# A change to a kernel

A Trainium2 kernel in raw Bass. Each change is traced through the code before it is run; then its result is given, and at the end why.

## The inputs

From the reference program:

~~~python
D_MODEL = 1024
BATCH = 1
SEQ = 1024
DEPTH = 1
MIX_WIDTH = D_MODEL
SB_HEADS = 8
SB_HEAD_DIM = 64
SB_WIDTH = SB_HEADS * SB_HEAD_DIM
SB_SCALE = SB_HEAD_DIM ** -0.5
MLA_HEADS = 4
QK_NOPE = 128
QK_ROPE = 64
V_DIM = 128
Q_LORA = 256
KV_LORA = 128
MLA_WIDTH = MLA_HEADS * V_DIM
MLA_SCALE = (QK_NOPE + QK_ROPE) ** -0.5
ROPE_BASE = 10000.0
IN_COLS = 3 * SB_WIDTH + Q_LORA + KV_LORA + QK_ROPE
D_FF = 4 * D_MODEL
BLOCK_Q = 128
NORM_EPS = 1e-6
_first_inputs = first_inputs
_narrow_inputs = first_inputs
MEM_LEN = 256
BRANCH_WIDTH = 512
N_BRANCHES = 5
GDN_HEADS = 4
GDN_HEAD_DIM = 128
GDN_CONV = 4
GDN_CHUNK = 64
CONF_WIDTH = 31
SWA_Q_HEADS = 8
SWA_KV_HEADS = 2
SWA_HEAD_DIM = 64
WINDOW = 128
REL_BUCKETS = 32
REL_MAX_DIST = 128
LRU_BLOCKS = 8
LRU_BLOCK_W = BRANCH_WIDTH // LRU_BLOCKS
LRU_CONV = 4
LRU_C = 8.0
XATTN_HEADS = 4
XATTN_HEAD_DIM = BRANCH_WIDTH // XATTN_HEADS
IN_COLS_2 = sum(SPLIT_SIZES)
_first_inputs_2 = second_inputs
def setup_inputs(seed=0):
    out = dict(first_inputs(seed))
    for name, value in second_inputs(seed + 1).items():
        if name != "x":
            out[name + "_2"] = value
    return out
def setup_inputs(seed=0):
    import zlib
    import numpy as np
    out = dict(_drawn_inputs(seed))
    spreads = {}
    factors = {'g_pre_2': 3.256,
     'g_post_2': 6.338,
     'b_in_2': 7.649,
     'a_log_2': 3.627,
     'a_dt_bias_2': 2.75,
     'a_norm_g_2': 26.596,
     'b_dw_b_2': 2.77,
     'b_ln_g_2': 29.917,
     'b_ln_b_2': 32.864,
     'c_sinks_2': 200.0,
     'rel_bias_2': 200.0,
     'd_conv_b_2': 62.376,
     'd_w_a_2': 64.0,
     'd_b_a_2': 64.0,
     'd_w_x_2': 64.0,
     'd_b_x_2': 42.896,
     'd_lambda_2': 56.408,
     'g_mem_2': 4.809,
     'd_conv_w_2': 8.0}
    for name, (base, spread) in spreads.items():
        noise = np.random.default_rng([zlib.crc32(name.encode()), seed]).standard_normal(out[name].shape)
        drawn = base * np.exp(spread * noise) if base else spread * noise
        out[name] = __import__('jax').numpy.asarray(drawn.astype(out[name].dtype))
    for name, factor in factors.items():
        out[name] = (out[name] * factor).astype(out[name].dtype)
    return out
~~~

## The kernel

This version passes the check below. Parts that the changes do not touch are left out, as marked.

~~~python
from collections import namedtuple
from contextlib import ExitStack, contextmanager
from math import pi
import numpy as np
import concourse.bass as bass
from concourse import mybir
F32 = mybir.dt.float32
I32 = mybir.dt.int32
F32R = mybir.dt.float32r
ALU = mybir.AluOpType
ACT = mybir.ActivationFunctionType
AX = mybir.AxisListType
P = 128
S = 1024
NB = S // P
D = 1024
DC = D // P
HALF = 512
QUARTER = S // 4
F_FF = 4 * D
SB_H, SB_D = 8, 64
MLA_H, NOPE, ROPE = 4, 128, 64
MLA_SCALE = float((NOPE + ROPE) ** -0.5)
Q_LORA, KV_LORA = 256, 128
MEM = 256
BW = 512
# ... lines 27 to 32 left out
C_ID = 0
# ... lines 34 to 37 left out
C_NGE = C_NONE + P
C_NCAUSAL = C_NGE + P
# ... lines 40 to 43 left out
C_LVL = C_QS + 8
# ... lines 45 to 60 left out
    half = ROPE // 2
# ... lines 62 to 81 left out
A_CONST = 0
A_PAR = A_CONST + C_W + -C_W % 8
A_SMALL = A_PAR + PAR_W + -PAR_W % 8
A_RES = A_SMALL + 80
A_SPLIT = A_RES + DC * S
A_WORK = A_SPLIT + 2 * DC * S
A_Y = A_WORK + 6 * S
# ... lines 89 to 92 left out
        self.hi, self.lo = hi, lo
    def __getitem__(self, key):
        return Split(self.hi[key], self.lo[key])
class Mem:
    def __init__(self, nc):
        self.nc = nc
        self.base = nc.sbuf_base + (-nc.sbuf_base) % 32
        self.ps = nc.alloc_psum_tensor("psum", [P, 8, HALF], F32)[:, :, :]
# ... lines 101 to 110 left out
        self.weights = Split(self.at("w_hi", A_WORK + 2 * S, F32R, 2, S), self.at("w_lo", A_WORK + 4 * S, F32R, 2, S))
    def at(self, name, column, dtype, *shape):
        t = self.nc.alloc_sbuf_tensor_at(f"{name}_{self.nc.next_id()}", [P] + list(shape), dtype,
                                         offset=self.base + 4 * column)
        return t[(slice(None),) * (len(shape) + 1)]
    def c(self, at, w=P):
        return self.const[:, at:at + w]
    def p(self, name, k=0, w=1):
        at = PAR[name][0] + k
# ... lines 120 to 138 left out
    at = nc.next_id()
# ... lines 140 to 145 left out
    pe.matmul(out, w.hi, x.hi, start=first, stop=False)
    pe.matmul(out, w.hi, x.lo, start=False, stop=False)
    return pe.matmul(out, w.lo, x.hi, start=False, stop=last)
def halves(v):
    return [v[:, h * HALF:(h + 1) * HALF] for h in range(2)]
# ... lines 151 to 159 left out
def woven(*lanes):
    due = [[next(lane), n, lane] for n, lane in enumerate(lanes)]
    while due:
        turn = min(due, key=lambda entry: (entry[0], entry[1]))
        at = next(turn[2], None)
        if at is None:
            due.remove(turn)
        else:
            turn[0] = at
class Rounds:
# ... lines 170 to 174 left out
        self.at = [start]
# ... lines 176 to 188 left out
    def steps(self, u):
        _, g, kb, c0 = self.rounds[u]
# ... lines 191 to 227 left out
def first_block(nc, m, d):
# ... lines 229 to 231 left out
    slots = [("in1", j) for j in range(N_IN1)] + [("qn", 0), ("qr", 0), ("kv", 0)]
    N_FRONT = len(slots)
# ... lines 234 to 236 left out
    N = 32
    def unit_at(j, h):
        return units.index((j, h))
    def latent_unit(n):
        return (("qn", n // 2, n % 2), ("qr", n // 2 - 4, n % 2), ("kn", n // 2 - 8, n % 2), ("vm", n - 24, 0))[n // 8]
# ... lines 242 to 244 left out
    qr = m.at("q_rope", A_RES, F32, 4, S)
    vm = m.at("v_latent", A_RES + 4 * S, F32, NB, BW)
    xn = m.split
    m.clear(top=A_SPLIT, end=A_WORK)
    normed_at = m.top
# ... lines 250 to 255 stand in the diff
        return kn_parts[h // 2][:, h % 2]
    m.clear(top=A_Y, end=A_T)
    sq, total, plain = m.take(2, HALF), m.take(2, HALF), m.take(2, HALF)
# ... lines 259 to 262 left out
    q, k, v = m.take(2, S), m.take(2, S), m.take(2, NB, P)
    soft, run, aw = m.take(3, 2, HALF), m.take(2, 2, HALF), m.take(2, 2, HALF)
    so_three = m.take(3, S)
    ao = Split(m.at("attended_hi", A_Y, F32R, DC, S), m.at("attended_lo", A_Y + DC * S, F32R, DC, S))
    m.clear(top=A_T)
    so_last, vt = m.take(S), m.take(S)
    T = MLA_H * NB
    rows_order = list(range(NB))
    def row_of(t):
        return rows_order[t // MLA_H]
    small = m.take(3, T)
    osum, first_sum, peak, gains = m.take(HALF), m.take(HALF), m.take(T, 2), m.take(DC)
    dg = m.at("diagonals", A_CONST + C_LVL + -C_LVL % 8, F32, 2, P)
    sums = (first_sum, osum)
    osq = [halves(vt)[h] for h in range(2)]
    nm, rs, ri = (small[:, j] for j in range(3))
    so = [so_three[:, j] for j in range(3)] + [so_last]
    mo = [kv_parts[0], kv_parts[1], mo_last, tab[:, 0]]
    lsq = [res[:, 0], res[:, 1]]
    lroot = res[:, 2]
    z_ps = [m.ps[:, 2 * s:2 * s + 2, :] for s in range(2)]
# ... lines 284 to 289 stand in the diff
    U, per_pair = plan.n, plan.per_pair
    T_LOW = pace(len(units)) + 2.0
# ... lines 292 to 303 stand in the diff
        return pace(unit_at(FRONT.index(("v", i)), 1) + 1) + 8.0
    hidden = Split(m.at("hidden_hi", A_Y, F32R, DC, S), m.at("hidden_lo", A_Y + DC * S, F32R, DC, S))
    square = m.at("hidden_plain", A_Y + DC * S, F32, DC, S)
    scaled_x = m.at("normed_plain", A_SPLIT + DC * S, F32, DC, S)
    resid = m.res
    tmp = m.at("relu", A_T + S, F32, 2, HALF)
    squares = m.at("squares", A_T, F32, 2, HALF)
# ... lines 311 to 314 left out
    n_ps, a_ps, b_ps = m.ps[:, 6], m.ps[:, 6], m.ps[:, 7]
    first_up = ff.index("up", 0, 0)
    last_down = (FF_PARTS - 1) * DC
    RING, TICK = 6, 5.5
    stream = Pace((0, step_at[T] + 1.0), (len(ff.units), step_at[T] + 1.0 + TICK * len(ff.units)))
# ... lines 320 to 329 left out
    with phase(nc, "params_in", "levels_in", "x_a", "x_b", "x_c", "x_d", "pos_in", "reduced", "sines", "signed", "tables_out",
# ... lines 331 to 361 left out
        def slot_due(n):
            if n - 2 < N_IN1:
                return pace(max(unit_at(n - 2, 0), unit_at(n - 2, 1)) + 1)
            if n - 2 < N_FRONT:
                return gemm_at + gemm_pace * {0: 8, 1: 16, 2: 32}[n - 2 - N_IN1]
            return stream(ff.done_at[n - 2 - N_FRONT])
# ... lines 368 to 373 left out
        def _(sp):
            def inputs():
# ... lines 376 to 380 left out
                for h in range(2):
                    yield -8.0 + 3.0 * h
                    cut = slice(h * HALF, (h + 1) * HALF)
# ... lines 384 to 398 left out
            def weights():
                for n, (kind, j) in enumerate(slots):
# ... lines 401 to 403 left out
                    to = raw[:, n % 2]
# ... lines 405 to 417 left out
            def stick():
                for i in range(SB_H // 2):
                    yield max(pair_ready(i) + 3.0, plan.at[(i - 1) * per_pair + 1] if i >= 2 else 0.0)
                    for what in ("q", "k"):
                        r = turn(FRONT.index((what, i)))
                        sp.wait_ge(stored[r % 3], 16 * (stores_before(r) + 1))
                    sp.wait_ge(v_out, 16 * (i + 1))
                    if i >= 2:
                        sp.wait_ge(av_done, (i - 1) * per_pair)
                    to = staged[i % 2]
                    sp.dma_start(q[:, i % 2], d["in1"][i]).then_inc(to, 16)
                    sp.dma_start(k[:, i % 2], d["in1"][i + SB_H // 2]).then_inc(to, 16)
                    sp.dma_start(v[:, i % 2], d["v_sb"][i]).then_inc(to, 16)
# ... lines 431 to 446 left out
            def residual():
                for h in range(2):
                    cut = slice(h * HALF, (h + 1) * HALF)
# ... lines 450 to 460 left out
            def spill():
                for h in range(2):
                    cut = slice(h * HALF, (h + 1) * HALF)
# ... lines 464 to 471 left out
        def _(pe):
            def norm():
                for j in range(DC):
                    yield t_norm1[0] - 6.0 + j
                    if j == 0:
                        pe.wait_ge(params_in, 32)
                    pe.wait_ge(squared, j + 1)
                    pe.matmul(l_ps, m.c(C_ONE), sq[:, j % 2], start=j == 0, stop=j == DC - 1).then_inc(gathered, 1)
                yield t_norm1[1] + 2.0
                pe.wait_ge(added, DC - 1)
                pe.wait_ge(logged, 1)
                pe.matmul(l_ps, m.c(C_ONE), total[:, 1], start=True, stop=True).then_inc(summed, 1)
            def gemm():
                for n, (j, h) in enumerate(units):
                    for kk in range(DC):
# ... lines 487 to 496 left out
                        cut = slice(kk * P, (kk + 1) * P)
# ... lines 498 to 517 left out
            def stick():
                for u in range(U + 2):
                    if u < U:
                        yield plan.time(u, 0.0)
                        scores_of(u)
                    if 1 <= u <= U:
                        yield plan.time(u, 0.05)
                        sums_of(u - 1)
                    if u >= 2:
                        yield plan.time(u, 0.1)
                        values_of(u - 2)
            def scores_of(u):
                i, g, kb, c0 = plan.rounds[u]
# ... lines 531 to 535 left out
                for e in range(2):
                    rows = slice(64 * e, 64 * e + 64)
                    mm = pe.matmul(z_ps[u % 2][:, e, c0:HALF], k[rows, s, kb * P:(kb + 1) * P],
                                   q[rows, s, g * HALF + c0:(g + 1) * HALF], start=True, stop=True, skip_group_check=True)
                if kb >= 4 * g:
                    for e in range(2):
                        mm = pe.matmul(z_ps[u % 2][:, e, c0:c0 + P], m.c(C_ID), m.c(C_NGE), start=False, stop=True,
                                       skip_group_check=True)
                mm.then_inc(z_done, 1)
            def sums_of(u):
                i, g, kb, c0 = plan.rounds[u]
                pe.wait_ge(sp_ready, u + 1)
                for e in range(2):
                    mm = pe.matmul(z_ps[u % 2][:, e, c0:HALF], m.c(C_NGEQ), soft[:, u % 3, e, c0:HALF], start=False, stop=True,
                                   skip_group_check=True)
# ... lines 551 to 557 left out
            def values_of(u):
                i, g, kb, c0 = plan.rounds[u]
# ... lines 560 to 566 left out
            def latent():
# ... lines 568 to 579 left out
                for n in range(N):
# ... lines 581 to 591 left out
                    if n >= 3:
                        pe.wait_ge(kept, n - 2)
                    out = m.ps[:, 5 + n % 3]
                    if kind in ("qn", "qr"):
                        for c in range(2):
                            at = slice((2 * j + c) * P, (2 * j + c + 1) * P)
                            hi, lo, source = ws.hi[:, s, at], ws.lo[:, s, at], normed[:, c]
                            pe.matmul(out, hi, halves(source.hi)[h], start=c == 0, stop=False)
                            pe.matmul(out, hi, halves(source.lo)[h], start=False, stop=False)
                            mm = pe.matmul(out, lo, halves(source.hi)[h], start=False, stop=c == 1)
                    elif kind == "kn":
                        at, source = slice(j * P, (j + 1) * P), normed[:, 2]
                        pe.matmul(out, ws.hi[:, s, at], halves(source.hi)[h], start=True, stop=False)
                        pe.matmul(out, ws.hi[:, s, at], halves(source.lo)[h], start=False, stop=False)
                        mm = pe.matmul(out, ws.lo[:, s, at], halves(source.hi)[h], start=False, stop=True)
# ... lines 607 to 655 stand in the diff
                    pe.wait_ge(out_added, 3 * n + 3)
                    if n == 0:
                        pe.wait_ge(o_kept, 2 * SB_H // 2)
                    if n >= 1:
                        pe.wait_ge(out_logged, n)
                    pe.matmul(out_ps(n), m.c(C_ONE), osum, start=True, stop=True).then_inc(out_summed, 1)
            def feed_units():
                for n, (kind, j, h, slot) in enumerate(ff.units):
                    source = {"o": ao, "up": xn, "down": hidden}[kind]
                    bank = m.ps[:, n % RING]
                    for kk in range(DC):
                        yield stream(n + kk / DC)
                        if kk == 0:
# ... lines 669 to 674 stand in the diff
                            if n == 5:
                                pe.wait_ge(t_low, T)
                            if n == DC:
                                pe.wait_ge(out_lo, 16)
# ... lines 679 to 690 left out
                        cut = slice(kk * P, (kk + 1) * P)
# ... lines 692 to 722 left out
        def _(act):
# ... lines 724 to 730 left out
            def norm():
                for h in range(2):
                    for j in range(DC):
                        yield t_norm1[h] - 8.0 + j
                        act.wait_ge(x_in[2 * h + j // 4], 16)
                        n = h * DC + j
                        if n >= DC + 2:
                            act.wait_ge(added, max(j - 2, 1))
                        elif n >= 2:
                            act.wait_ge(gathered, n - 1)
                        act.activation(sq[:, n % 2], halves(x[:, j])[h], ACT.Square).then_inc(squared, 1)
            def norm_roots():
                for h in range(2):
# ... lines 744 to 748 left out
                    act.activation(total[:, h], l_ps, ACT.Ln, bias=m.c(C_EPS, 1), scale=1.0 / D).then_inc(logged, 1)
                    act.wait_ge(logged, h + 1)
                    act.activation(total[:, h], total[:, h], ACT.Exp, scale=-0.5).then_inc(rooted, 1)
                    for j in range(DC):
                        yield t_norm1[h] + 6.0 + 1.2 * j
                        act.wait_ge(scaled, h * DC + j + 1)
                        act.activation(halves(xn.hi[:, j])[h], plain[:, j % 2], ACT.Copy).then_inc(hi_done, 1)
            def high(n):
# ... lines 757 to 766 stand in the diff
                    yield max(pace(n + 1) + 0.2, t_norm1[0] + 15.0 + 0.1 * n)
                    kind, i = FRONT[j]
                    act.wait_ge(unit_done, n + 1)
                    if n in (0, 2):
                        act.wait_ge(scaled, DC * (h + 1))
                    if kind == "low" and i < 3:
                        act.activation(halves(low[:, i])[h], gp[n % 2], ACT.Copy).then_inc(unit_kept, 1)
# ... lines 774 to 783 left out
                    act.activation(halves(res[:, r % 3])[h], gp[n % 2], ACT.Copy,
                                   scale=float(SB_D ** -0.5) if kind == "q" else 1.0).then_inc(unit_kept, 1)
# ... lines 786 to 799 left out
            def stick():
# ... lines 801 to 817 left out
            def latent():
# ... lines 819 to 841 left out
                act.activation(lroot, s_ps, ACT.Ln, bias=m.c(C_EPS, 1), scale=1.0 / KV_LORA).then_inc(lat_logged, 1)
                act.wait_ge(lat_logged, 2)
                act.activation(lroot, lroot, ACT.Exp, scale=-0.5).then_inc(lat_rooted, 1)
                yield T_LOW + 19.0
                act.wait_ge(lat_scaled, 3)
                act.activation(normed.hi[:, 2], low[:, 2], ACT.Copy).then_inc(lat_hi, 1)
                for n in range(N):
                    yield gemm_at + n * gemm_pace + 1.8
                    kind, j, h = latent_unit(n)
                    act.wait_ge(product_done, n + 1)
                    if n == 8:
                        act.wait_ge(lat_lo, 3)
                        act.wait_ge(k_rope, 1)
                    if n == 16:
                        act.wait_ge(product_done, 16)
                    if kind == "qn":
                        to = halves(qn[:, j])[h]
                    elif kind == "qr":
                        to = halves(qr[:, j])[h]
                    elif kind == "kn":
                        to = halves(kn(j))[h]
# ... lines 863 to 882 stand in the diff
                    for j in range(4):
                        yield t_out[n] + 0.7 * j
                        if kind == "sb":
                            act.wait_ge(o_kept, 2 * j + half + 1)
                        else:
                            act.wait_ge(l_kept, T // 2 * (n - 1))
# ... lines 889 to 892 left out
                        act.activation(osq[j % 2], halves(source[j])[half], ACT.Square).then_inc(out_squared, 1)
                    yield t_out[n] + 4.6
                    act.wait_ge(out_summed, n + 1)
                    act.activation(osum, out_ps(n), ACT.Ln, bias=m.c(C_EPS, 1), scale=1.0 / BW).then_inc(out_logged, 1)
                    act.wait_ge(out_logged, n + 1)
                    act.activation(osum, osum, ACT.Exp, scale=-0.5).then_inc(out_rooted, 1)
                    for j in range(4):
                        yield t_out[n] + 7.0 + 0.8 * j
                        act.wait_ge(out_scaled, 4 * n + j + 1)
                        if n == 0 and j == 0:
                            act.wait_ge(av_done, U)
                        act.activation(halves(ao.hi[:, 4 * (kind == "mla") + j])[half], halves(source[j])[half], ACT.Copy).then_inc(out_hi, 1)
# ... lines 905 to 949 left out
            def last_roots():
                for h in range(2):
# ... lines 952 to 960 left out
                    act.activation(both_roots, root, ACT.Exp, scale=-1.0).then_inc(fin_inverse, 1)
                    act.wait_ge(fin_inverse, h + 1)
                    act.activation(root, root, ACT.Exp, scale=-0.5).then_inc(fin_rooted, 1)
                    yield d_end[h] + 7.8
                    act.wait_ge(pre_sum, h + 1)
                    act.activation(both_roots, both_roots, ACT.Ln, bias=m.c(C_EPS, 1), scale=1.0 / D).then_inc(pre_logged, 1)
                    act.wait_ge(pre_logged, h + 1)
                    act.activation(both_roots, both_roots, ACT.Exp, scale=-0.5).then_inc(pre_rooted, 1)
                    for j in range(DC):
                        yield d_end[h] + 10.8 + calm[h] * j
                        act.wait_ge(u_scaled, h * DC + j + 1)
                        act.activation(halves(xn.hi[:, j])[h], halves(scaled_x[:, j])[h], ACT.Copy).then_inc(u_hi, 1)
            woven(norm(), norm_roots(), tables(), stick(), latent(), outputs(), values(), gemm(), hidden_units(), mlp_sums(), mlp_roots(), last_sums(), last_roots(), weights())
        @block.gpsimd
        def _(pool):
            def norm():
                for h in range(2):
                    for j in range(1, DC, 2):
                        yield t_norm1[h] + 6.7 + 1.2 * j
                        pool.wait_ge(hi_done, h * DC + j + 1)
                        pool.tensor_tensor(halves(xn.lo[:, j])[h], plain[:, j % 2], halves(xn.hi[:, j])[h].bitcast(F32),
# ... lines 982 to 991 stand in the diff
                    if plan.steps(u) == 0:
                        continue
                    yield plan.time(u, 0.75)
                    i, g, kb, c0 = plan.rounds[u]
# ... lines 996 to 999 left out
                    if plan.begins(u):
                        pool.tensor_copy(new[:, :, c0:HALF], part[:, :, c0:HALF]).then_inc(sum_ready, 1)
                        continue
                    c1 = plan.rounds[u - 1][3]
                    pool.wait_ge(sum_ready, plan.sums(u - 1))
# ... lines 1005 to 1010 stand in the diff
                        yield o_end[h] + 6.7 + 1.1 * j
                        pool.wait_ge(mlp_hi, h * DC + j + 1)
                        pool.tensor_tensor(halves(xn.lo[:, j])[h], halves(scaled_x[:, j])[h], halves(xn.hi[:, j])[h].bitcast(F32),
                                           ALU.subtract).then_inc(mlp_odd, 1)
                for h in range(2):
                    for j in range(1, DC, 2):
                        yield d_end[h] + 11.5 + calm[h] * j
# ... lines 1018 to 1024 stand in the diff
                count = 0
                def step(ins):
# ... lines 1027 to 1037 left out
                for j, shift in enumerate((0.25, 0.0)):
# ... lines 1039 to 1052 left out
            def norm():
                for j in range(1, DC):
                    yield t_norm1[1] - 7.0 + j
                    dve.wait_ge(squared, DC + j + 1)
                    if j >= 2:
                        dve.wait_ge(added, j - 1)
                    dve.tensor_tensor(total[:, 1], sq[:, 0] if j == 1 else total[:, 1], sq[:, j % 2], ALU.add).then_inc(added, 1)
# ... lines 1060 to 1077 left out
            def stick():
                for u in range(U):
                    i, g, kb, c0 = plan.rounds[u]
# ... lines 1081 to 1095 left out
            def keep(u):
                i, g, kb, c0 = plan.rounds[u]
                dve.wait_ge(av_done, u + 1)
                dve.tensor_copy(so[i][:, g * HALF:(g + 1) * HALF], o_ps).then_inc(o_kept, 1)
            def latent():
# ... lines 1101 to 1109 left out
                dve.tensor_tensor(kr, kr, low[:, 4], ALU.add).then_inc(k_rope, 1)
# ... lines 1111 to 1115 left out
                for c in range(2):
                    dve.wait_ge(lat_hi, c + 1)
                    dve.tensor_tensor(normed.lo[:, c], low[:, c], normed.hi[:, c].bitcast(F32), ALU.subtract).then_inc(lat_lo, 1)
# ... lines 1119 to 1123 left out
                dve.tensor_tensor(normed.lo[:, 2], low[:, 2], normed.hi[:, 2].bitcast(F32), ALU.subtract).then_inc(lat_lo, 1)
                yield gemm_at + 16 * gemm_pace + 2.0
                dve.wait_ge(kept, 16)
                for j in range(2):
                    dve.tensor_tensor(qr[:, j], qr[:, j], tab[:, 0], ALU.mult).then_inc(q_turned, 1)
                    dve.tensor_tensor(qr[:, 2 + j], qr[:, 2 + j], tab[:, 1], ALU.mult).then_inc(q_turned, 1)
                yield gemm_at + 22 * gemm_pace
# ... lines 1131 to 1174 stand in the diff
                    for j in range(1, 4):
                        yield t_out[n] + 0.7 * j + 0.8
                        dve.wait_ge(out_squared, 4 * n + j + 1)
                        if j >= 2:
                            dve.wait_ge(out_added, 3 * n + j - 1)
                        elif n >= 1:
                            dve.wait_ge(out_scaled, 4 * n)
                        dve.tensor_tensor(osum, osq[0] if j == 1 else osum, osq[j % 2], ALU.add).then_inc(out_added, 1)
                    for j in range(4):
                        yield t_out[n] + 6.2 + 0.8 * j
# ... lines 1185 to 1198 stand in the diff
                for n, (kind, j, h, _) in enumerate(ff.units):
                    if kind == "up":
                        continue
# ... lines 1202 to 1206 left out
                    dve.tensor_tensor(part, m.ps[:, n % RING], part, ALU.add).then_inc(joined, 1)
            def hidden_units():
                for n, (kind, j, h, _) in enumerate(ff.units):
# ... lines 1210 to 1218 left out
                    dve.tensor_tensor(halves(hidden.lo[:, j % DC])[h], part, halves(hidden.hi[:, j % DC])[h].bitcast(F32),
                                      ALU.subtract).then_inc(h_lo, 1)
# ... lines 1221 to 1284 left out
def wide(column):
    return column.unsqueeze(2).to_broadcast([P, 4, P])
# ... lines 1287 to 1320 left out
    def index(self, kind, tile, half=1):
# ... lines 1322 to 1377 left out
    rows = m.take(2, 3, BW)
    at, attn, qd, inv_t = m.take(2, BW), m.take(2, BW), m.take(2, BW), m.take(2, BW)
# ... lines 1380 to 1383 left out
    bias, mem_k, mem_v = m.take(8, 2 * P), m.take(BT, MEM), m.take(MEM // P, BW)
    wq, wk, wv, wvt = m.take(2, BT, P), m.take(2, 2, 2 * P), m.take(2, 2 * P), m.take(2, 2, P)
    sc, pt, wy = m.take(2, 4, 2 * P), m.take(2, 2, BW), m.take(2, BW)
    mx, nm, rs, ri, dk, es = (m.take(2, 4) for _ in range(6))
    cy, csq, croot = m.take(BT, S), m.take(2, S), m.take(S)
    gp = [m.ps[:, n] for n in range(2)]
    pb, ib, sb = [m.ps[:, n] for n in (2, 3)], [m.ps[:, n] for n in (4, 5)], [m.ps[:, n] for n in (6, 7)]
# ... lines 1391 to 1395 left out
    U = 3 * NB
# ... lines 1397 to 1454 left out
            def weights():
                for n, (kind, j) in enumerate(st.slots):
                    yield pace(max(st.done_at[n - 2], 0)) if n >= 2 else -10.0 + n
                    if n >= 2:
                        sp.wait_ge(w_lo, n - 1)
                    to = raw[:, n % 2]
                    if kind == "in2":
                        sp.dma_start(to, d["w_in2"][j]).then_inc(landed[n % 2], 16)
                    else:
                        sp.dma_start(to, d["w_gate"][j]).then_inc(landed[n % 2], 16)
# ... lines 1465 to 2384 left out
        self.slots, self.units, self.starts, self.at, self.tick = [], [], [], 0.0, tick
# ... lines 2386 to 2413 left out
def merge_phase(nc, m, d):
    st = Merge(5.5)
    N, RING = len(st.units), 6
# ... lines 2417 to 2448 left out
        def slot_due(n):
            return st.end(st.done_at[n - 2] - 1) if n >= 2 else -4.0 + n
# ... lines 2451 to 2499 left out
            def outputs():
                for h in range(2):
                    for j in range(DC):
                        yield out_end[h] + 7.0 + (2.0 if h == 0 else 1.0) * j
                        dve_count = h * sum(not by_pool(i) for i in range(DC)) + sum(not by_pool(i) for i in range(j + 1))
                        pool_count = h * sum(by_pool(i) for i in range(DC)) + sum(by_pool(i) for i in range(j + 1))
                        if by_pool(j):
                            sp.wait_ge(done_pool, pool_count)
                        else:
                            sp.wait_ge(done_dve, dve_count)
                        sp.dma_start(d["out"][j * P:(j + 1) * P, h * HALF:(h + 1) * HALF], halves(out[:, j])[h]).then_inc(all_out, 16)
                sp.wait_ge(all_out, 16 * 2 * DC)
# ... lines 2512 to 2546 left out
            def norm():
                for h in range(2):
                    yield out_end[h] + 3.0
                    pe.wait_ge(gathered, (DC - 1) * (h + 1))
                    if h:
                        pe.wait_ge(logged, 1)
                    pe.matmul(n_sum, m.c(C_ONE), total[:, h], start=True, stop=True).then_inc(summed, 1)
# ... lines 2554 to 2557 left out
            def weights():
                for n in range(2, len(st.slots)):
                    yield slot_due(n) + 0.1
                    act.wait_ge(landed[n % 2], 16 * (n // 2))
                    act.wait_ge(unit_done, st.done_at[n - 2])
                    run(ws.hi[:, n % 2], raw[:, n % 2], ACT.Copy).then_inc(w_hi, 1)
# ... lines 2564 to 2606 left out
            def outputs():
                for h in range(2):
                    for j in range(DC):
                        n = st.index("out", j, h)
                        yield st.end(n) + 0.2
                        act.wait_ge(unit_done, n + 1)
                        run(halves(out[:, j])[h], m.ps[:, n % RING], ACT.Copy).then_inc(out_kept, 1)
                        q = h * DC + j
                        if q >= 2:
                            act.wait_ge(gathered, (q - 2) // DC * (DC - 1) + max((q - 2) % DC, 1))
                        act.wait_ge(out_kept, q + 1)
                        run(sq[:, j % 2], halves(out[:, j])[h], ACT.Square).then_inc(squared, 1)
# ... lines 2619 to 2628 left out
            def weights():
                for n in range(2, len(st.slots)):
                    yield slot_due(n) + 1.3
                    pool.wait_ge(w_hi, n - 1)
                    pool.tensor_tensor(ws.lo[:, n % 2], raw[:, n % 2], ws.hi[:, n % 2].bitcast(F32), ALU.subtract).then_inc(w_lo, 1)
            def outputs():
                for h in range(2):
                    for j in range(DC):
                        if not by_pool(j):
                            continue
                        yield out_end[h] + 6.0 + (2.0 if h == 0 else 0.7) * (j + 1)
                        q = h * DC + j
                        part = halves(out[:, j])[h]
                        pool.wait_ge(scaled, q + 1)
                        pool.wait_ge(res_in[q % 4], 16 * (q // 4 + 1))
                        pool.tensor_tensor(part, part, halves(res[:, j])[h], ALU.add).then_inc(done_pool, 1)
# ... lines 2645 to 2745 left out
    kr = w_in[:, 1920:1984]
    qb = w_qb.reshape(Q_LORA, MLA_H, NOPE + ROPE)
    qr = qb[:, :, NOPE:].reshape(Q_LORA, MLA_H * ROPE)
# ... lines 2749 to 2827 left out
~~~

## The check

Each version is built for the chip and then run in the instruction-level simulator with its race detector on. The run must end, and the outputs must be finite and agree with the reference within bounds. A version can fail by a data race, a semaphore race, a deadlock, NaN or inf, wrong values, a read of memory that it has not written, or a refusal by the build. The simulator fills memory that was never written with NaN and refuses most reads of bytes that still belong to an earlier tile.

## Change 1, to the kernel above

~~~diff
--- before.py
+++ after.py
@@ -250,6 +250,8 @@
     normed = m.take_split("low", 3, S)
     tab, qn, kr, pr, pt = m.take(2, S), m.take(4, S), m.take(S), m.take(S), m.take(S)
     mo_last = m.take(S)
+    pr_even, pt_even = m.at("probs_even", A_WORK + 2 * S, F32, S), m.at("turned_even", A_WORK + 4 * S, F32, S)
+    prs, pts = (pr_even, pr), (pt_even, pt)
     kn_parts = m.at("k_low", normed_at, F32, 2, S), m.at("k_high", normed_at + 3 * S, F32, 2, S)
     kv_parts = m.at("o_a", normed_at + 2 * S, F32, S), m.at("o_b", normed_at + 5 * S, F32, S)
     def kn(h):
@@ -284,6 +286,7 @@
     o_ps = m.ps[:, 4]
     gp = [m.ps[:, 5], m.ps[:, 6]]
     s_ps = m.ps[:, 5:7, :].rearrange("p a f -> p (a f)")
+    z_first = m.ps[:, 0:2, :].rearrange("p a f -> p (a f)")
     l_ps = m.ps[:, 7]
     pace = Pace((0, 25.0), (2, 37.0), (4, 52.0), (len(units), 235.0))
     plan = Rounds(104.0, 9.0)
@@ -292,12 +295,19 @@
     gemm_at, gemm_pace = T_LOW + 24.0, 2.0
     step_at = [gemm_at + N * gemm_pace + 3.0]
     for t in range(T + 2):
-        step_at.append(step_at[-1] + 5.6 + 4.4 * (row_of(min(t, T - 1)) + 1) / NB)
+        narrow = (plan.at[U] + 2.0 - step_at[0]) / (T // 2)
+        step_at.append(step_at[-1] + (narrow if t < T // 2 else 0.7 + 0.76 * (row_of(min(t, T - 1)) + 1)))
     t_norm1 = (18.0, 27.0)
-    t_out = [plan.at[U] + 20.0, plan.at[U] + 29.0, max(plan.at[U] + 38.0, step_at[T // 2 + 1]), step_at[T] + 3.0]
+    t_out = [plan.at[U] + 12.0, plan.at[U] + 26.0, plan.at[U] + 40.0, step_at[T] + 10.0]
+    def in_step(t, share):
+        return step_at[t] + share * (step_at[t + 1] - step_at[t])
     OUT = [("sb", 0), ("sb", 1), ("mla", 0), ("mla", 1)]
     def out_ps(n):
         return m.ps[:, 7] if n == 3 else o_ps
+    def scores(t):
+        if row_of(t) < HALF // P:
+            return m.ps[:, 5 + t % 2]
+        return s_ps if t % 2 else z_first
     def wide(t):
         return sum(row_of(v) >= HALF // P for v in range(t + 1))
     def pair_ready(i):
@@ -607,49 +617,56 @@
                     else:
                         mm = three_passes(pe, out, normed[:, 2, j * P:(j + 1) * P], ws[:, s, HALF:S], True, True)
                     mm.then_inc(product_done, 1)
-                for t in range(T + 1):
+                for t in range(T + 2):
                     if t < T:
                         yield step_at[t]
-                        b, h = row_of(t), t % MLA_H
-                        if t == 0:
-                            pe.wait_ge(kept, N)
-                            pe.wait_ge(q_rope, 2)
-                            pe.wait_ge(k_rope, 1)
-                        else:
-                            pe.wait_ge(t_low, t)
-                            if wide(t - 1):
-                                pe.wait_ge(t_high, wide(t - 1))
-                        n = (b + 1) * P
-                        rows = slice(64 * (h % 2), 64 * (h % 2) + 64)
-                        for c in range(0, n, HALF):
-                            w = min(HALF, n - c)
-                            pe.matmul(s_ps[:, c:c + w], qn[:, h, b * P:(b + 1) * P], kn(h)[:, c:c + w], start=True, stop=False)
-                            mm = pe.matmul(s_ps[:, c:c + w], qr[rows, h // 2, b * P:(b + 1) * P], kr[rows, c:c + w],
-                                           start=False, stop=True)
-                            if c + w < n:
-                                mm.then_inc(s_first, 1)
-                        mm = pe.matmul(s_ps[:, b * P:(b + 1) * P], m.c(C_ID), m.c(C_NCAUSAL), start=False, stop=True,
-                                       skip_group_check=True)
-                        mm.then_inc(s_done, 1)
-                    if t >= 1:
-                        yield step_at[t] + 0.1
+                        scores_of_step(t)
+                    if 1 <= t <= T:
+                        yield in_step(t, 0.4)
                         w = t - 1
-                        pe.wait_ge(t_low, t)
+                        pe.wait_ge(p_ready, w + 1)
+                        for kb in range(row_of(w) + 1):
+                            cut = slice(kb * P, (kb + 1) * P)
+                            mm = pe.transpose(scores(w)[:, cut], prs[w % 2][:, cut], m.c(C_ID))
+                        mm.then_inc(t_done, 1)
+                    if t >= 2:
+                        yield in_step(t, 0.6)
+                        w = t - 2
+                        pe.wait_ge(t_low, w + 1)
                         if wide(w):
                             pe.wait_ge(t_high, wide(w))
                         pe.wait_ge(l_kept, w)
                         pe.wait_ge(diagonal, w + 1)
                         pe.matmul(l_ps[:, P:2 * P], m.c(C_ONE), dg[:, w % 2], start=True, stop=True)
                         for kb in range(row_of(w) + 1):
-                            mm = pe.matmul(l_ps[:, 0:P], vm[:, kb, w % MLA_H * P:(w % MLA_H + 1) * P], pt[:, kb * P:(kb + 1) * P],
+                            mm = pe.matmul(l_ps[:, 0:P], vm[:, kb, w % MLA_H * P:(w % MLA_H + 1) * P], pts[w % 2][:, kb * P:(kb + 1) * P],
                                            start=(kb == 0), stop=(kb == row_of(w)))
                         mm.then_inc(l_done, 1)
-                    if t < T:
-                        yield step_at[t] + 0.6 * (step_at[t + 1] - step_at[t])
-                        pe.wait_ge(p_ready, t + 1)
-                        for kb in range(b + 1):
-                            mm = pe.transpose(s_ps[:, kb * P:(kb + 1) * P], pr[:, kb * P:(kb + 1) * P], m.c(C_ID))
-                        mm.then_inc(t_done, 1)
+            def scores_of_step(t):
+                b, h = row_of(t), t % MLA_H
+                n = (b + 1) * P
+                if t == 0:
+                    pe.wait_ge(kept, N)
+                    pe.wait_ge(q_rope, 2)
+                    pe.wait_ge(k_rope, 1)
+                if t >= 2:
+                    pe.wait_ge(t_low, t - 1)
+                    if wide(t - 2):
+                        pe.wait_ge(t_high, wide(t - 2))
+                if t == T // 2:
+                    pe.wait_ge(a_ready, U)
+                if t == T // 2 + 1:
+                    pe.wait_ge(t_low, t - 1)
+                rows, to = slice(64 * (h % 2), 64 * (h % 2) + 64), scores(t)
+                for c in range(0, n, HALF):
+                    w = min(HALF, n - c)
+                    pe.matmul(to[:, c:c + w], qn[:, h, b * P:(b + 1) * P], kn(h)[:, c:c + w], start=True, stop=False)
+                    mm = pe.matmul(to[:, c:c + w], qr[rows, h // 2, b * P:(b + 1) * P], kr[rows, c:c + w],
+                                   start=False, stop=True)
+                    if c + w < n:
+                        mm.then_inc(s_first, 1)
+                mm = pe.matmul(to[:, b * P:(b + 1) * P], m.c(C_ID), m.c(C_NCAUSAL), start=False, stop=True, skip_group_check=True)
+                mm.then_inc(s_done, 1)
             def outputs():
                 for n in range(4):
                     yield t_out[n] + (3.5 if n < 3 else 9.0)
@@ -669,6 +686,9 @@
                             pe.wait_ge(w_lo, N_FRONT + slot + 1)
                             if n == 0:
                                 pe.wait_ge(out_lo, 12)
+                                pe.wait_ge(t_low, T - 1)
+                                pe.wait_ge(t_high, wide(T - 2))
+                            if n == 2:
                                 pe.wait_ge(a_ready, U)
                             if n == 4:
                                 pe.wait_ge(out_logged, 3)
@@ -757,10 +777,12 @@
                 act.wait_ge(landed[n % 2], 16 * (n // 2) + 16)
                 if n >= 2:
                     act.wait_ge(*slot_free(n))
+                if n == N_FRONT + 1:
+                    act.wait_ge(t_done, T - 1)
                 act.activation(ws.hi[:, n % 2], raw[:, n % 2], ACT.Copy).then_inc(w_hi, 1)
             def weights():
                 for n in range(len(slots)):
-                    yield slot_due(n) + (0.1 if n >= N_FRONT + 2 else 0.9) if n >= 2 else 0.1 * n
+                    yield step_at[T] + 4.0 if n == N_FRONT + 1 else slot_due(n) + (0.1 if n >= N_FRONT + 2 else 0.9) if n >= 2 else 0.1 * n
                     high(n)
             def gemm():
                 for n, (j, h) in enumerate(units):
@@ -863,20 +885,25 @@
                     else:
                         to = vm[:, j]
                     act.activation(to, m.ps[:, 5 + n % 3], ACT.Copy).then_inc(kept, 1)
-                for t in range(T):
-                    yield step_at[t] + 0.3 * (step_at[t + 1] - step_at[t])
-                    act.wait_ge(negated, t + 1)
-                    n = (row_of(t) + 1) * P
+                for t in range(T + 1):
                     if t >= 1:
-                        act.wait_ge(t_done, t)
-                    act.activation(pr[:, 0:n], s_ps[:, 0:n], ACT.Exp, bias=nm[:, t:t + 1],
-                                   scale=MLA_SCALE, accum_out=rs[:, t:t + 1]).then_inc(p_ready, 1)
-                    yield step_at[t] + 0.8 * (step_at[t + 1] - step_at[t])
-                    act.wait_ge(t_done, t + 1)
-                    if t >= 1:
-                        act.wait_ge(l_done, t)
-                    w = min(n, HALF)
-                    act.activation(pt[:, 0:w], s_ps[:, 0:w], ACT.Copy).then_inc(t_low, 1)
+                        yield in_step(t, 0.55)
+                        w = t - 1
+                        cols = min((row_of(w) + 1) * P, HALF)
+                        act.wait_ge(t_done, w + 1)
+                        if w >= 2:
+                            act.wait_ge(l_done, w - 1)
+                        act.activation(pts[w % 2][:, 0:cols], scores(w)[:, 0:cols], ACT.Copy).then_inc(t_low, 1)
+                    if t < T:
+                        yield in_step(t, 0.8)
+                        act.wait_ge(negated, t + 1)
+                        n = (row_of(t) + 1) * P
+                        if t >= 2:
+                            act.wait_ge(t_done, t - 1)
+                        if t == 0:
+                            act.wait_ge(product_done, N)
+                        act.activation(prs[t % 2][:, 0:n], scores(t)[:, 0:n], ACT.Exp, bias=nm[:, t:t + 1],
+                                       scale=MLA_SCALE, accum_out=rs[:, t:t + 1]).then_inc(p_ready, 1)
             def outputs():
                 for n, (kind, half) in enumerate(OUT):
                     source = so if kind == "sb" else mo
@@ -982,10 +1009,12 @@
                                            ALU.subtract).then_inc(lo_odd, 1)
             def weights():
                 for n in range(len(slots)):
-                    yield slot_due(n) + (1.3 if n >= N_FRONT + 2 else 2.0) if n >= 2 else 0.2 + 0.1 * n
+                    yield step_at[T] + 7.0 if n == N_FRONT + 1 else slot_due(n) + (1.3 if n >= N_FRONT + 2 else 2.0) if n >= 2 else 0.2 + 0.1 * n
                     pool.wait_ge(w_hi, n + 1)
                     if n >= 2:
                         pool.wait_ge(*slot_free(n))
+                    if n == N_FRONT + 1:
+                        pool.wait_ge(l_done, T - 1)
                     pool.tensor_tensor(ws.lo[:, n % 2], raw[:, n % 2], ws.hi[:, n % 2].bitcast(F32), ALU.subtract).then_inc(w_lo, 1)
             def stick():
                 for u in range(U):
@@ -1005,6 +1034,17 @@
                     pool.tensor_tensor(new[:, :, c1:HALF], old[:, :, c1:HALF], part[:, :, c1:HALF], ALU.add).then_inc(sum_ready, 1)
                     if c1 > c0:
                         pool.tensor_copy(new[:, :, c0:c1], part[:, :, c0:c1]).then_inc(sum_ready, 1)
+            def outputs():
+                for n, (kind, half) in enumerate(OUT):
+                    source = so if kind == "sb" else mo
+                    for j in range(4):
+                        yield t_out[n] + 9.5 + 1.3 * j
+                        to = 4 * (kind == "mla") + j
+                        pool.wait_ge(out_hi, 4 * n + j + 1)
+                        if n == 2 and j == 0:
+                            pool.wait_ge(out_lo, 2 * 4)
+                        pool.tensor_tensor(halves(ao.lo[:, to])[half], halves(source[j])[half], halves(ao.hi[:, to])[half].bitcast(F32),
+                                           ALU.subtract).then_inc(out_lo, 1)
             def mlp_low():
                 for h in range(2):
                     for j in range(1, DC, 2):
@@ -1018,7 +1058,7 @@
                         pool.wait_ge(u_hi, h * DC + j + 1)
                         pool.tensor_tensor(halves(xn.lo[:, j])[h], halves(scaled_x[:, j])[h], halves(xn.hi[:, j])[h].bitcast(F32),
                                            ALU.subtract).then_inc(u_odd, 1)
-            woven(norm(), stick(), mlp_low(), weights())
+            woven(norm(), stick(), outputs(), mlp_low(), weights())
         @block.vector
         def _(dve):
             def tables():
@@ -1131,44 +1171,49 @@
                 for j in range(2):
                     dve.wait_ge(q_turned, 2 * j + 2)
                     dve.tensor_tensor(qr[:, j], qr[:, j], qr[:, 2 + j], ALU.add).then_inc(q_rope, 1)
-                for t in range(T + 1):
+                for t in range(T + 2):
                     if t < T:
                         n = (row_of(t) + 1) * P
                         if n > HALF:
-                            yield step_at[t] + 0.12 * (step_at[t + 1] - step_at[t])
+                            yield in_step(t, 0.2)
                             dve.wait_ge(s_first, wide(t))
-                            dve.tensor_reduce(peak[:, t, 0:1], s_ps[:, 0:HALF], AX.X, ALU.max).then_inc(max_done, 1)
-                            yield step_at[t] + 0.22 * (step_at[t + 1] - step_at[t])
+                            dve.tensor_reduce(peak[:, t, 0:1], scores(t)[:, 0:HALF], AX.X, ALU.max).then_inc(max_done, 1)
+                            yield in_step(t, 0.4)
                             dve.wait_ge(s_done, t + 1)
-                            dve.tensor_reduce(peak[:, t, 1:2], s_ps[:, HALF:n], AX.X, ALU.max).then_inc(max_done, 1)
+                            dve.tensor_reduce(peak[:, t, 1:2], scores(t)[:, HALF:n], AX.X, ALU.max).then_inc(max_done, 1)
                             dve.wait_ge(max_done, t + 1 + wide(t))
                             dve.tensor_scalar(nm[:, t:t + 1], peak[:, t, 0:1], peak[:, t, 1:2], -MLA_SCALE, ALU.max, ALU.mult).then_inc(negated, 1)
                         else:
-                            yield step_at[t] + 0.22 * (step_at[t + 1] - step_at[t])
+                            yield in_step(t, 0.3)
                             dve.wait_ge(s_done, t + 1)
-                            dve.tensor_reduce(peak[:, t, 0:1], s_ps[:, 0:n], AX.X, ALU.max).then_inc(max_done, 1)
+                            dve.tensor_reduce(peak[:, t, 0:1], scores(t)[:, 0:n], AX.X, ALU.max).then_inc(max_done, 1)
                             dve.wait_ge(max_done, t + 1)
                             dve.tensor_scalar(nm[:, t:t + 1], peak[:, t, 0:1], -MLA_SCALE, None, ALU.mult).then_inc(negated, 1)
-                    if t >= 1:
-                        yield step_at[t] + 0.4 * (step_at[t + 1] - step_at[t])
+                    if 1 <= t <= T:
                         w = t - 1
+                        n = (row_of(w) + 1) * P
+                        if n > HALF:
+                            yield in_step(t, 0.55)
+                            dve.wait_ge(t_done, w + 1)
+                            if w >= 2:
+                                dve.wait_ge(l_done, w - 1)
+                            dve.tensor_copy(pts[w % 2][:, HALF:n], scores(w)[:, HALF:n]).then_inc(t_high, 1)
+                        yield in_step(t, 0.65)
+                        dve.wait_ge(p_ready, w + 1)
+                        dve.reciprocal(ri[:, w:w + 1], rs[:, w:w + 1]).then_inc(inverted, 1)
+                        if w >= 2:
+                            dve.wait_ge(l_done, w - 1)
+                        dve.wait_ge(inverted, w + 1)
+                        dve.tensor_scalar(dg[:, w % 2], m.c(C_ID), ri[:, w:w + 1], None, ALU.mult).then_inc(diagonal, 1)
+                    if t >= 2:
+                        yield in_step(t, 0.85)
+                        w = t - 2
                         b = row_of(w)
-                        dve.wait_ge(l_done, t)
+                        dve.wait_ge(l_done, w + 1)
                         to = mo[w % MLA_H][:, b * P:(b + 1) * P]
                         dve.tensor_copy(to, l_ps[:, 0:P]).then_inc(l_copied, 1)
-                        dve.wait_ge(l_copied, t)
+                        dve.wait_ge(l_copied, w + 1)
                         dve.tensor_tensor(to, to, l_ps[:, P:2 * P], ALU.mult).then_inc(l_kept, 1)
-                    if t < T:
-                        yield step_at[t] + 0.5 * (step_at[t + 1] - step_at[t])
-                        dve.wait_ge(p_ready, t + 1)
-                        dve.reciprocal(ri[:, t:t + 1], rs[:, t:t + 1]).then_inc(inverted, 1)
-                        dve.wait_ge(inverted, t + 1)
-                        dve.tensor_scalar(dg[:, t % 2], m.c(C_ID), ri[:, t:t + 1], None, ALU.mult).then_inc(diagonal, 1)
-                        if n > HALF:
-                            yield step_at[t] + 0.8 * (step_at[t + 1] - step_at[t])
-                            dve.wait_ge(t_done, t + 1)
-                            dve.wait_ge(l_done, t)
-                            dve.tensor_copy(pt[:, HALF:n], s_ps[:, HALF:n]).then_inc(t_high, 1)
             def outputs():
                 for n, (kind, half) in enumerate(OUT):
                     source, gain = (so, m.p("sb_g", 0, 4)) if kind == "sb" else (mo, m.p("mla_g", 0, 4))
@@ -1185,14 +1230,6 @@
                         dve.wait_ge(out_rooted, n + 1)
                         part = halves(source[j])[half]
                         dve.scalar_tensor_tensor(part, part, gain[:, j:j + 1], osum, ALU.mult, ALU.mult).then_inc(out_scaled, 1)
-                    for j in range(4):
-                        yield t_out[n] + 9.5 + 0.8 * j
-                        to = 4 * (kind == "mla") + j
-                        dve.wait_ge(out_hi, 4 * n + j + 1)
-                        if n == 2 and j == 0:
-                            dve.wait_ge(out_lo, 2 * 4)
-                        dve.tensor_tensor(halves(ao.lo[:, to])[half], halves(source[j])[half], halves(ao.hi[:, to])[half].bitcast(F32),
-                                          ALU.subtract).then_inc(out_lo, 1)
             def adds():
                 yield stream(0)
                 dve.tensor_tensor(gains, m.p("final_g", 0, 8), m.p("pre_g", 0, 8), ALU.mult).then_inc(gains_ready, 1)
~~~

### Trace

1. Hunks, in diff order.
- Buffers: `pr_even`, `pt_even` are placed at A_WORK+2S and A_WORK+4S; `prs`, `pts` alternate by step.
- `z_first`: banks 0-1. `s_ps`: banks 5-6.
- Times: `step_at`, `t_out`, `in_step`, `scores(t)`.
- PE latent: scores of t, transposes of t-1, values of t-2; semaphores `s_first`, `s_done`, `t_done`, `l_done`.
- PE feed: units 0 and 2 get changed waits.
- ACT: weight slot N_FRONT+1 waits for `t_done`; `t_low` copies and exps are reordered.
- Pool: slot N_FRONT+1 waits for `l_done`; `outputs` now makes `ao.lo` and increments `out_lo`.
- DVE: max of t, high copy and diagonal of t-1, keep of t-2 (`l_kept`); the `ao.lo` subtracts are removed.

2. Constants. T = MLA_H * NB = 32 and `row_of(t) = t // 4`, so steps 0-15 are narrow and 16-31 wide. Narrow scores use bank 5 or 6. Wide even steps use banks 0-1, wide odd steps banks 5-6.

3. Can scores overwrite live PSUM? At t=2, bank 5 needs step 0's copy, and `t_low >= 1` gives it. At t=16, banks 0-1 come from the stick rounds and `a_ready >= U` stands before the write. At t=17, banks 5-6 need steps 14 and 15, and `t_low >= 16` covers both. At t=18, `t_low >= 17` and `t_high >= wide(16) = 1` cover step 16. At t=31, `t_low >= 30` and `t_high >= wide(29) = 14` cover step 29.

4. Feed banks. Unit 0 writes bank 0, last used by step 30: `t_low >= 31` and `t_high >= 15` are its two copies. Unit 2 waits for `a_ready`. Unit 5 writes bank 5 after `t_low >= 32`. These are ordered.

5. Double buffers. `exp(t)` writes `prs[t % 2]` after `t_done >= t-1`, which includes step t-2's transposes. `pts[w % 2]` is rewritten after `l_done >= w-1`, so the values of w-2 are finished. `dg[w % 2]` has the same wait. `l_ps` is rewritten only after `l_kept >= w`.

6. `pr_even` and `pt_even` are slot 0 of `ws.hi` and `ws.lo`. Is weight N_FRONT+1 in slot 0? That needs N_FRONT odd, and the line that sets N_IN1 is left out. Its parity stays open. If it is slot 0, `t_done >= 31` ends the last `pr_even` read (step 30) and `l_done >= 31` the last `pt_even` read.

7. Moved subtracts. Each Pool subtract waits for `out_hi >= 4n+j+1`, reads `source` and `ao.hi` in SBUF, and writes SBUF, which is legal for GpSimd. `out_lo` reaches 4, 8, 12, 16. At n=2 the `out_lo >= 8` wait holds writes back until both sb halves have been read.

8. The middle of the pipeline for cycles, at t=10. PE issues scores 10, transposes 9, values 8. Values 8 needs `l_kept >= 8` and `diagonal >= 9`, both issued by DVE in its step 9. ACT's copy 9 needs `l_done >= 8`, from PE step 9. DVE's keep 8 needs `l_done >= 9`, from PE step 10, whose waits are already met. No cycle is there. At t=16, whether ACT issues the last stick activation before its copy of step 15 rests on times left out.

9. The tail, where generators meet. `woven` always advances the generator with the smallest yielded time, so those times fix each queue's program order. Let E = `step_at[32]`. `step_at` gets 34 appends and has indices 0..34. For t=32 and 33 the width is 0.7 + 0.76 * 8 = 6.78, since `row_of(min(t, T - 1))` is 7. So step_at[33] = E+6.78 and step_at[34] = E+13.56.

10. PE: transposes of 31 at in_step(32, 0.4) = E+2.71, values of 30 at E+4.07, values of 31 at in_step(33, 0.6) = E+10.85. ACT's copy 31 is at E+3.73. Weight N_FRONT+1 is at E+4 on ACT and E+7 on Pool. Pool's wait for `l_done >= 31` is met by the PE item at E+4.07, ahead of feed unit 1 at E+6.5. That part closes.

11. DVE: the keep of step 31 runs at t=33, after `yield in_step(t, 0.85)` = E+6.78+5.763 = E+12.54. It makes the 32nd `l_kept`.

12. DVE outputs for n=3: `t_out[3]` = E+10. With j=1, `yield t_out[n] + 0.7 * j + 0.8` gives E+11.5, followed by `dve.wait_ge(out_squared, 4 * n + j + 1)`, a wait for 14. Since 11.5 < 12.54, this wait sits in the DVE queue before the keep of step 31.

13. Who makes `out_squared` 13 and 14? ACT outputs, n=3, j=0 and j=1. Each is preceded by `act.wait_ge(l_kept, T // 2 * (n - 1))` = 16 * 2 = 32. The three earlier halves give exactly 12 squares, so 14 cannot be reached without passing this wait.

14. Could `l_kept` be 32 already? It is incremented once per w, only in the DVE latent keep. The keep of w=30 is at in_step(32, 0.85) = E+5.76 and brings 31. The 32nd stands behind the DVE wait. The Trainium skill's PSUM page describes the VectorE queue as strict FIFO, so it cannot pass.

15. Does the replaced schedule show the same inversion? Its last width was 5.6+4.4 = 10.0, so the last keep was at E+4.0. Its `t_out[3]` was E+3.0 or later, putting the DVE wait at E+4.5, after the keep. The new two-step lag moves the keep to E+12.54, while the output start moved only to E+10.

16. Forecast. DVE waits for `out_squared` 14, ACT waits for `l_kept` 32, and that increment is behind the waiting DVE instruction. The cycle follows from issue order alone, on every schedule. The slot parity of step 6 is only possible, and the tail cycle holds whichever way it falls. A deadlock is expected.

Verdict before the run: it deadlocks (chance of passing: 4 in 100).

### Result

The version deadlocked.

~~~text
DeadlockException: Deadlock detected!
simulate(): machine quiescent with 23 timeline(s) still parked — deadlock:
  Core 0: ACT waits for DVE, DVE waits for ACT.
  Core 0: ACT is stuck at I-7685 (EventSemaphore, just before kernel.py:920): l_kept_167 (Sem173) is 31 and must be >= 32. DVE I-10059 (TensorTensor, kernel.py:1216) would add 1, but comes 7 instructions after I-10048, where DVE is stuck.
  Core 0: DVE is stuck a
~~~

## Trying a fix

Steps 11 to 14 found it. The message's `l_kept` 31 against 32 is ACT's wait, and I-10059 is DVE's keep of step 31, queued seven instructions behind I-10048. The text about DVE's own wait is cut. A repair can queue that keep first.

~~~diff
--- before.py
+++ after.py
@@ -299,5 +299,5 @@
         step_at.append(step_at[-1] + (narrow if t < T // 2 else 0.7 + 0.76 * (row_of(min(t, T - 1)) + 1)))
     t_norm1 = (18.0, 27.0)
-    t_out = [plan.at[U] + 12.0, plan.at[U] + 26.0, plan.at[U] + 40.0, step_at[T] + 10.0]
+    t_out = [plan.at[U] + 12.0, plan.at[U] + 26.0, plan.at[U] + 40.0, step_at[T] + 13.0]
     def in_step(t, share):
         return step_at[t] + share * (step_at[t + 1] - step_at[t])
~~~

With E = `step_at[T]`, the keep is queued at E+12.54 and the first DVE output wait moves to E+14.5. PE's sum moves to E+22, before feed unit 4 at E+23, and the last `out_lo` to about E+26.4, before unit 8 at E+45. A further inversion in left-out feed or weight code is possible, and the deadlock may have hidden the open slot parity of step 6. A pass is still the likelier outcome. Chance of passing: 76 in 100.

The patched version passed the check.

The pass confirms that the queue order of DVE was the fault: with `t_out[3]` at E+13.0 the keep at E+12.54 comes first. The patch cures it by moving the yielded times of the last output half three units later. The pass does not fix the slot parity of step 6, which rests on left-out lines, nor prove any hunk alone, and the patched version was not run on a chip.

## Why change 1 failed

The deciding rule is in-order issue within one queue: an increment that stands behind a wait cannot serve that wait. The yielded times in the code fix the order, and the Trainium skill's PSUM page calls the VectorE and ScalarE queues strict FIFO. A chip would therefore hang too (not run). Before the change the keep lagged only one step, so at E+4.0 it stood ahead of the add at E+4.5.

The trace in hindsight. The forecast was right, and steps 11 to 14 decided it.

Step 15 is loose, not false, in "`t_out[3]` was E+3.0 or later": it was exactly `step_at[T] + 3.0`. The `max` belonged to the third entry. The order found there stands.

Step 6 left the slot parity open and step 8 left the last stick activation open, both for left-out lines. The patched version keeps those lines and passes, so the check found no fault there.

To carry over. When a software pipeline gains a step of lag and queue order comes from yielded times, recompute the times of the increments that moved, the last one in the tail included. Compare each with every wait on the same engine whose producer needs that increment, directly or through other engines.
